# A change to a kernel

A Trainium2 kernel in Tile. Each change is traced through the code before it is run; then its result is given, and at the end why.

## The inputs

From the reference program:

~~~python
D_MODEL = 1024
BATCH = 1
SEQ = 2048
DEPTH = 1
CHUNK = 64
D_MIX = D_MODEL
HEAD_DIM = 64
ATT_WIDTH = 3 * D_MIX // 8
ATT_HEADS = ATT_WIDTH // HEAD_DIM
ATT_PAST_CHUNKS = 8
ATT_BAND = (ATT_PAST_CHUNKS + 1) * CHUNK
REL_CLIP = 128
ML_WIDTH = 3 * D_MIX // 8
ML_HEADS = ML_WIDTH // HEAD_DIM
CONV_WIDTH = 4
GLA_WIDTH = D_MIX - ATT_WIDTH - ML_WIDTH
GLA_HEADS = 4
GLA_DV = GLA_WIDTH // GLA_HEADS
GLA_DK = GLA_DV // 2
GLA_KW = GLA_HEADS * GLA_DK
GLA_RANK = 16
GLA_TAU = 16.0
IN_SPLITS = (ATT_WIDTH, ATT_WIDTH, ATT_WIDTH, ATT_WIDTH,
             ML_WIDTH, ML_WIDTH, ML_WIDTH, ML_WIDTH, ML_HEADS, ML_HEADS, ML_WIDTH,
             GLA_KW, GLA_KW, GLA_WIDTH, GLA_RANK, GLA_WIDTH)
D_IN = sum(IN_SPLITS)
EPS = 1e-6
NEG = -1e30
kernel_name = "hymba_chunk_attn_mlstm_gla_trunk"
_drawn_inputs = setup_inputs
def setup_inputs(seed: int = 0) -> dict:
    key = jax.random.key(seed)
    ks = jax.random.split(key, 12)
    f32 = jnp.float32
    x = jax.random.normal(ks[0], (BATCH, SEQ, D_MODEL), f32)
    norm_g = 1.0 + 0.1 * jax.random.normal(ks[1], (DEPTH, D_MODEL), f32)
    w_in = jax.random.normal(ks[2], (DEPTH, D_MODEL, D_IN), f32) * D_MODEL ** -0.5
    f_bias = jnp.broadcast_to(jnp.linspace(3.0, 6.0, ML_HEADS, dtype=f32), (DEPTH, ML_HEADS))
    i_bias = 0.1 * jax.random.normal(ks[3], (DEPTH, ML_HEADS), f32)
    b_gates = jnp.concatenate([i_bias, f_bias + 0.1 * jax.random.normal(ks[4], (DEPTH, ML_HEADS), f32)], axis=-1)
    conv_w = jax.random.normal(ks[5], (DEPTH, CONV_WIDTH, 2 * ML_WIDTH), f32) * CONV_WIDTH ** -0.5
    w_alpha = jax.random.normal(ks[6], (DEPTH, GLA_RANK, GLA_KW), f32) * GLA_RANK ** -0.5
    b_alpha = 0.1 * jax.random.normal(ks[7], (DEPTH, GLA_KW), f32)
    rel_bias = 0.1 * jax.random.normal(ks[8], (DEPTH, ATT_HEADS, 2 * REL_CLIP + 1), f32)
    ml_norm_g = 1.0 + 0.1 * jax.random.normal(ks[9], (DEPTH, ML_WIDTH), f32)
    gla_norm_g = 1.0 + 0.1 * jax.random.normal(ks[10], (DEPTH, GLA_WIDTH), f32)
    k_out, k_fin = jax.random.split(ks[11])
    w_out = jax.random.normal(k_out, (DEPTH, D_MIX, D_MODEL), f32) * D_MIX ** -0.5
    final_g = 1.0 + 0.1 * jax.random.normal(k_fin, (D_MODEL,), f32)
    return {"x": x, "norm_g": norm_g, "w_in": w_in, "b_gates": b_gates, "conv_w": conv_w,
            "w_alpha": w_alpha, "b_alpha": b_alpha, "rel_bias": rel_bias, "ml_norm_g": ml_norm_g,
            "gla_norm_g": gla_norm_g, "w_out": w_out, "final_g": final_g}
def setup_inputs(seed=0):
    import zlib
    import numpy as np
    out = dict(_drawn_inputs(seed))
    spreads = {}
    factors = {'b_alpha': 4.268, 'rel_bias': 22.3, 'ml_norm_g': 3.071}
    for name, (base, spread) in spreads.items():
        noise = np.random.default_rng([zlib.crc32(name.encode()), seed]).standard_normal(out[name].shape)
        drawn = base * np.exp(spread * noise) if base else spread * noise
        out[name] = __import__('jax').numpy.asarray(drawn.astype(out[name].dtype))
    for name, factor in factors.items():
        out[name] = (out[name] * factor).astype(out[name].dtype)
    return out
~~~

## The kernel

This version passes the check below. Parts that the changes do not touch are left out, as marked.

~~~python
from contextlib import ExitStack
import concourse.bass as bass
import concourse.tile as tile
from concourse import mybir
from concourse.masks import make_identity
from concourse._compat import with_exitstack
FP32 = mybir.dt.float32
FR = mybir.dt.float32r
AF = mybir.ActivationFunctionType
ALU = mybir.AluOpType
AX = mybir.AxisListType
PSUM = bass.MemoryType.PSUM
DRAM = bass.MemoryType.DRAM
P = 128
D = 1024
KT = D // P
QT = 512
ST = 256
L = 128
NC = QT // L
AH, MH, GH = 6, 6, 4
EPS = 1e-6
NEG = -1e30
AHEAD = 1500
G0 = 96
class Flow:
    def __init__(self):
        self.t = 0.0
        self.chains = {}
        self.idle = []
    def start(self, name, gen):
        assert name not in self.chains, name
        self.chains[name] = [gen, self.t]
    def step(self, name):
        c = self.chains[name]
        try:
            pe, gap = next(c[0])
        except StopIteration:
            del self.chains[name]
            return
        self.t += pe
        c[1] = self.t + gap
    def piece(self, us):
        self.t += us
        for n in list(self.chains):
            if n in self.chains and self.chains[n][1] <= self.t:
                self.step(n)
    def need(self, name):
        while name in self.chains:
            n = min(self.chains, key=lambda m: self.chains[m][1])
            if self.chains[n][1] > self.t:
                self.idle.append((name, n, self.chains[n][1] - self.t))
                self.t = self.chains[n][1]
            self.step(n)
    finish = need
def run_all(gen):
    for _ in gen:
        pass
def merge(a, b, na, nb):
    acc = 0
    live = True
# ... lines 62 to 76 left out
def spread(a, na, b, nb):
    run_all(merge(a, b, na, nb))
def f32(ap):
    return ap.bitcast(FP32)
@with_exitstack
def trunk_kernel(ctx: ExitStack, tc: tile.TileContext, xT, x, w_f, w_t, w_o, w_gates, norm_g, conv_w,
                 gate_sel, one_row, bias, ml_g, gla_g, final_g, out):
    nc = tc.nc
    S = x.shape[0]
    NQ = S // QT
    dram = ctx.enter_context(tc.tile_pool(name="dram", bufs=1, space=DRAM))
    const = ctx.enter_context(tc.tile_pool(name="const", bufs=1))
    q_d = dram.tile([AH // 2, 2, P, S], FP32, name="q_d")
    k_d = dram.tile([AH, 2, 64, S], FP32, name="k_d")
    v_d = dram.tile([AH, S, P], FP32, name="v_d")
    ga_d = dram.tile([P, 3, S], FP32, name="ga_d")
    y_d = dram.tile([NQ, P, KT, QT], FP32, name="y_d")
    ident = const.tile([P, P], FP32, name="ident")
    make_identity(nc, ident)
    ones = const.tile([P, P], FP32, name="ones")
    nc.vector.memset(ones, 1.0)
    mhalf = const.tile([P, 16], FP32, name="mhalf")
    nc.vector.memset(mhalf, -0.5)
    turn = {"n": 0}
    def other():
        turn["n"] += 1
        return nc.gpsimd if turn["n"] % 3 == 0 else nc.vector
    ctx.enter_context(tc.manual_schedule(engines={mybir.EngineType.PE}))
    flow = Flow()
    psum_i = ctx.enter_context(tc.tile_pool(name="psum_i", bufs=2, space=PSUM))
    pg_ = ctx.enter_context(ExitStack())
    wring = pg_.enter_context(tc.tile_pool(name="wring", bufs=5))
    wraws = pg_.enter_context(tc.tile_pool(name="wraws", bufs=2))
    xs = pg_.enter_context(tc.tile_pool(name="xs", bufs=KT))
    ev = pg_.enter_context(tc.tile_pool(name="ev", bufs=2))
    with ExitStack() as pa_:
        psum = pa_.enter_context(tc.tile_pool(name="psum", bufs=1, space=PSUM))
        xraws = pa_.enter_context(tc.tile_pool(name="xraws", bufs=4, side="right"))
        gpool = pa_.enter_context(tc.tile_pool(name="gpool", bufs=5, side="right"))
        big = pa_.enter_context(tc.tile_pool(name="big", bufs=2, side="right"))
        one = pa_.enter_context(tc.tile_pool(name="one", bufs=1, side="right"))
        def bank(tag, n=1):
            return (psum_i if tag == "ip" else psum).tile([P, 512], FP32, name=tag, bufs=n)
# ... lines 120 to 122 left out
        def d_tile():
            return big.tile([P, 6, L], FP32, name="dd", bufs=1)
        ng = one.tile([P, KT], FP32, name="ng")
        cw = one.tile([P, 6, 4], FP32, name="cw")
        wg = one.tile([P, KT, 32], FP32, name="wg")
        nc.gpsimd.memset(wg, 0.0)
        onerow = one.tile([P, 1], FP32, name="onerow")
        gsel = one.tile([P, 2 * P], FP32, name="gsel")
        zero6 = one.tile([P, 1], FP32, name="zero6")[G0:G0 + MH]
        nc.vector.memset(zero6, 0.0)
        mlg = one.tile([P, 3], FP32, name="mlg")
        rows = one.tile([P, QT], FP32, name="rows")
        nc.gpsimd.memset(rows, 0.0)
        Cbd = one.tile([P, 3, 130], FP32, name="Cbd")
        nc.gpsimd.memset(Cbd, 0.0)
        sel = one.tile([P, 6, P], FR, name="sel")
        hl_nm = one.tile([P, QT], FR, name="hl_nm")
        hl_iw = one.tile([P, NC], FR, name="hl_iw")
# ... lines 141 to 150 left out
        cap = one.tile([P, L], FP32, name="cap")
        nc.gpsimd.memset(cap, 0.0)
        nc.gpsimd.affine_select(out=cap, in_=cap, pattern=[[1, L]], compare_op=ALU.is_ge, fill=NEG, base=0, channel_multiplier=-1)
        rst16 = one.tile([P, ST], FP32, name="rst16")
        nc.vector.memset(rst16, 1.0)
        nc.vector.memset(rst16.rearrange("p (b i) -> p b i", i=16)[:, :, 0:1], 0.0)
        hsel = one.tile([P, 4], FP32, name="hsel")
        hs4 = one.tile([P, 4, 32], FP32, name="hs4")
        nc.vector.memset(hs4, 0.0)
        msk = one.tile([P, 8, 16], FP32, name="msk")
# ... lines 161 to 170 left out
        glg = one.tile([P, 2], FP32, name="glg")
        Kt = one.tile([P, 7, P], FP32, name="Kt")
        nc.gpsimd.memset(Kt, 0.0)
        Qb = one.tile([P, 8, 4, 16], FP32, name="Qb")
        nc.gpsimd.memset(Qb, 0.0)
        NP = 4
        prd = one.tile([P, NP, ST], FP32, name="prd")
        nc.gpsimd.memset(prd, 0.0)
        st = {"zb": None, "m": zero6, "S": None, "B": None}
        def g_tile(shape):
            return gpool.tile(shape, FP32, name="g")
        def load_consts():
            nc.sync.dma_start(wg[:, :, 0:28], w_gates)
            nc.sync.dma_start(onerow, one_row)
            nc.sync.dma_start(gsel, gate_sel)
            nc.sync.dma_start(cw, conv_w)
            nc.sync.dma_start(mlg, ml_g)
            nc.vector.tensor_scalar(mlg, mlg, 0.25, None, op0=ALU.mult)
            nc.sync.dma_start(glg, gla_g)
            nc.vector.tensor_scalar(glg, glg, 0.5, None, op0=ALU.mult)
        def load_w(src, k):
            w = wring.tile([P, 2 * D], FR, name="w").rearrange("p (k l n) -> p k l n", k=k, l=2)
            with tc.high_priority(offset=AHEAD):
                raw = wraws.tile([P, D], FP32, name="wraw")
                nc.sync.dma_start(raw, src)
                rv = raw.rearrange("p (k n) -> p k n", k=k)
                nc.scalar.copy(w[:, :, 0, :], rv)
                other().tensor_tensor(w[:, :, 1, :], rv, f32(w[:, :, 0, :]), op=ALU.subtract)
            return w
        def proj_g(name, X, out_, per):
            w = load_w(w_f[_F.index(name)], KT)
            ps = bank("ip", 2)
            for k in range(KT):
                nc.tensor.matmul(ps, w[:, k, 0, :], X[k][:, 0, :], start=(k == 0), stop=False)
                nc.tensor.matmul(ps, w[:, k, 0, :], X[k][:, 1, :], start=False, stop=False)
                nc.tensor.matmul(ps, w[:, k, 1, :], X[k][:, 0, :], start=False, stop=(k == KT - 1))
                if k % per == per - 1:
                    yield
            out_.append(ps)
        def proj_f(name, X):
            out_ = []
            for _ in proj_g(name, X, out_, 4):
                flow.piece(12 * 0.227)
            return out_[0]
# ... lines 215 to 228 left out
        def log_sigmoid(pairs):
            for dst, src, ab in pairs:
                nc.scalar.activation(ab, src, AF.Abs)
                nc.vector.tensor_scalar(dst, src, 0.0, None, op0=ALU.min)
                nc.scalar.activation(ab, ab, AF.Exp, scale=-1.0)
            for dst, src, ab in pairs:
                nc.scalar.activation(ab, ab, AF.Ln, bias=1.0)
                nc.vector.tensor_tensor(dst, dst, ab, op=ALU.subtract)
        def prep_x(q):
            t0 = q * QT
            rs = big.tile([P, NC], FP32, name="rs")
            for tt in range(NC):
                xt = xraws.tile([P, D], FP32, name="xraw")
# ... lines 242 to 249 left out
        def prep(q, R, dg):
# ... lines 251 to 258 left out
            for g in range(4):
                raw = xraws.tile([P, 2, QT], FP32, name="xraw")
# ... lines 261 to 277 left out
        def split_x(raws):
            X = []
            with tc.high_priority(offset=AHEAD):
                for g in range(4):
                    for j in range(2):
                        xk = xs.tile([P, 2, QT], FR, name="x")
                        nc.scalar.copy(xk[:, 0, :], raws[g][:, j, :])
                        other().tensor_tensor(xk[:, 1, :], raws[g][:, j, :], f32(xk[:, 0, :]), op=ALU.subtract)
                        X.append(xk)
            return X
        def gates(q, g1, R):
# ... lines 289 to 298 left out
            ls = big.tile([P, QT], FP32, name="ls", bufs=1)
# ... lines 300 to 323 left out
            ml = big.tile([P, 1], FP32, name="ml")[G0:G0 + MH]
# ... lines 325 to 333 left out
            rt = big.tile([P, NC, 4, 2, 3], FP32, name="rt")
# ... lines 335 to 342 left out
            iwl = big.tile([P, MH, NC], FP32, name="iwl")
# ... lines 344 to 346 left out
        def sig_tile(ps):
            th = ev.tile([P, QT], FP32, name="e")
            with tc.high_priority(offset=AHEAD):
                nc.scalar.activation(th, ps, AF.Tanh, scale=0.5)
            return th
        def silu_tile(ps):
            th = sig_tile(ps)
            with tc.high_priority(offset=AHEAD):
                nc.vector.scalar_tensor_tensor(th, th, 1.0, ps, op0=ALU.add, op1=ALU.mult)
            return th
        def proj_v(X):
            vg = big.tile([P, NC, 256], FP32, name="vg", bufs=1)
            vs = []
            def evac1(tt, ps):
                v = ev.tile([P, AH, 2, 64], FR, name="hl")
                v5 = v.rearrange("p (a b) l d -> p a b l d", b=2)
                pv4 = ps[:, 0:384].rearrange("p (a b d) -> p a b d", b=2, d=64)
                nc.scalar.copy(vg[:, tt, P:2 * P], ps[:, 384:512])
                for b in range(2):
                    nc.scalar.copy(v5[:, :, b, b, :], pv4[:, :, b, :])
                    nc.vector.tensor_tensor(v5[:, :, b, 1 - b, :], pv4[:, :, b, :], f32(v5[:, :, b, b, :]), op=ALU.subtract)
                t0 = st["q"] * QT + tt * P
                nc.sync.dma_start(v_d[:, t0:t0 + P, :].rearrange("h t d -> t h d"), f32(v).rearrange("p h l d -> p h (l d)"))
            def evac0(tt, ps):
                v = big.tile([P, 6, 65], FP32, name="v", bufs=NC)
                vs.append(v)
                nc.scalar.activation(v[:, :, 0:64], ps[:, 0:384].rearrange("p (h d) -> p h d", h=6), AF.Copy, scale=1.0 / 32)
                nc.gpsimd.memset(v[:, :, 64:65], 1.0 / 32)
                nc.scalar.copy(vg[:, tt, 0:P], ps[:, 384:512])
            proj_t(0, X, evac0)
            yield vs, vg
            proj_t(1, X, evac1)
            yield
        def proj_z(X):
            z = big.tile([P, 2, QT], FP32, name="zg", bufs=1)
            pq = proj_f("gq", X)
            with tc.high_priority(offset=AHEAD):
                nc.scalar.activation(z[:, 0, :], pq, AF.Copy, scale=32.0 ** -0.5)
            pk = proj_f("gk", X)
            with tc.high_priority(offset=AHEAD):
                nc.scalar.copy(z[:, 1, :], pk)
            return z
        def proj_gg(X):
            gg = big.tile([P, 2, QT], FP32, name="gg", bufs=1)
            for b in range(2):
                ps = proj_f(f"gg{b}", X)
                th = silu_tile(ps)
                nc.gpsimd.tensor_scalar(gg[:, b, :], th, glg[:, b:b + 1], None, op0=ALU.mult)
            return gg
        def proj_m(X):
            qk = big.tile([P, 6, QT], FP32, name="qk", bufs=1)
            tail = big.tile([P, 6, 3], FP32, name="tail")
            for b in range(6):
                ps = proj_f(("mq" if b < 3 else "mk") + str(b % 3), X)
                zb = big.tile([P, 3 + QT], FP32, name="u", bufs=1)
                with tc.high_priority(offset=AHEAD):
                    nc.scalar.copy(zb[:, 3:], ps)
                if st["zb"] is None:
                    nc.gpsimd.memset(zb[:, 0:3], 0.0)
                else:
                    nc.gpsimd.tensor_copy(zb[:, 0:3], st["zb"][:, b, :])
                nc.gpsimd.tensor_copy(tail[:, b, :], zb[:, QT:QT + 3])
                acc = qk[:, b, :]
                nc.scalar.activation(acc, zb[:, 0:QT], AF.Copy, scale=cw[:, b, 0:1])
                for i in range(1, 4):
                    nc.vector.scalar_tensor_tensor(acc, zb[:, i:i + QT], cw[:, b, i:i + 1], acc, op0=ALU.mult, op1=ALU.add)
                th = ev.tile([P, QT], FP32, name="e")
                nc.scalar.activation(th, acc, AF.Tanh, scale=0.5)
                nc.vector.scalar_tensor_tensor(acc, th, 1.0, acc, op0=ALU.add, op1=ALU.mult)
            st["zb"] = tail
            return qk
        def proj_gm(X):
            gm = big.tile([P, 3, QT], FP32, name="gm", bufs=1)
            for a in range(3):
                th = sig_tile(proj_f(f"mo{a}", X))
                nc.gpsimd.tensor_scalar(th, th, 1.0, mlg[:, a:a + 1], op0=ALU.add, op1=ALU.mult)
                sl = silu_tile(proj_f(f"mg{a}", X))
                nc.gpsimd.tensor_tensor(gm[:, a, :], th, sl, op=ALU.mult)
            return gm
        def att_in(q, X, b, ps):
# ... lines 427 to 431 left out
            hl = ev.tile([P, 2, QT], FR, name="hl")
            scl = 0.125 if b < 3 else 1.0
            with tc.high_priority(offset=AHEAD):
                nc.scalar.activation(hl[:, 0, :], ps, AF.Copy, scale=scl)
                nc.vector.scalar_tensor_tensor(hl[:, 1, :], ps, scl, f32(hl[:, 0, :]), op0=ALU.mult, op1=ALU.subtract)
            if b < 3:
                nc.sync.dma_start(q_d[b, :, :, t0:t0 + QT].rearrange("l d t -> d l t"), f32(hl))
            else:
                for h in range(2):
                    nc.sync.dma_start(k_d[2 * (b - 3) + h, :, :, t0:t0 + QT].rearrange("l d t -> d l t"),
                                      f32(hl[64 * h:64 * h + 64]))
        A_TILES = [f"a{c}{i}" for c in "qkg" for i in range(3)]
        kept = []
        def proj_a(q, X):
            for b, name in enumerate(A_TILES):
                if q == NQ - 1 and (kept or not flow.chains):
                    kept.append((b, name))
                    continue
                att_in(q, X, b, proj_f(name, X))
        def proj_kept(X):
            for b, name in kept:
                out_ = []
                yield from proj_g(name, X, out_, 1)
                att_in(NQ - 1, X, b, out_[0])
        def m_tile(shape):
            return big.tile(shape, FP32, name="m", bufs=3)
        def mlstm_out(q, hf, cs, R):
            while "gm" not in R:
                yield 0.0, 1.0
            gm = R["gm"]
            ht_ps = bank("mt")
            for p in range(3):
                nc.tensor.transpose(out=ht_ps[:, p * P:(p + 1) * P], in_=hf[:, p * P:(p + 1) * P], identity=ident)
            hbt = m_tile([P, 3, P])
            nc.vector.tensor_tensor(hbt, ht_ps[:, 0:384].rearrange("p (a t) -> p a t", a=3), gm[:, :, cs], op=ALU.mult)
            nc.sync.dma_start(y_d[q, :, 3:6, cs], hbt)
            yield 0.35, 1.0
        def held_out(q, held, R):
            for c in range(NC - 1):
                while len(held) <= c:
                    yield 0.0, 1.0
                while flow.t < held[c][2]:
                    yield 0.0, held[c][2] - flow.t
                yield from mlstm_out(q, *held[c][0:2], R)
        def mlstm(q, qk, vs, R, held=None):
            rt, iwl = R["rt"], R["iwl"]
            for c in range(NC):
# ... lines 479 to 482 left out
                C = Cbd
                dd = d_tile()
                dps = [bank("s", 2) for _ in range(2)]
                for h in range(6):
                    nc.tensor.matmul(dps[h % 2][:, (h // 2) * L:(h // 2 + 1) * L], sel[:, h, :], hl_nm[:, cs], start=True, stop=True)
                for h in range(6):
                    e = 3 * (h % 2) + h // 2
                    nc.vector.scalar_tensor_tensor(dd[:, e, :], dps[h % 2][:, (h // 2) * L:(h // 2 + 1) * L], rt[:, c, 0, e:e + 1], cap,
                                                   op0=ALU.add, op1=ALU.min)
                nc.scalar.activation(dd, dd, AF.Exp)
                yield 0.7, 7.0 if c == 0 else 4.5
                sps = [bank("s", 2) for _ in range(2)]
                for h in range(6):
                    r = slice(64 * (h % 2), 64 * (h % 2) + 64)
                    nc.tensor.matmul(sps[h % 2][:, (h // 2) * L:(h // 2 + 1) * L], qk[r, 3 + h // 2, cs], qk[r, h // 2, cs],
                                     start=True, stop=True)
                kt_ps = bank("mt")
                for p in range(3):
                    nc.tensor.transpose(out=kt_ps[:, p * P:(p + 1) * P], in_=qk[:, 3 + p, cs], identity=ident)
                kw = m_tile([P, 6, 64])
                for b in range(2):
                    nc.vector.tensor_tensor(kw[:, 3 * b:3 * b + 3, :],
                                            kt_ps[:, :384].rearrange("p (a b d) -> p b a d", b=2, d=64)[:, b],
                                            rt[:, c, 1, 3 * b:3 * b + 3].unsqueeze(2).broadcast_to([P, 3, 64]), op=ALU.mult)
                for b in range(2):
                    sc = dd[:, 3 * b:3 * b + 3, :].rearrange("p a t -> p (a t)")
                    nc.vector.tensor_tensor(sc, sps[b][:, 0:3 * L], sc, op=ALU.mult)
                yield 1.0, 4.5
                ox = None
                if not first:
                    ox = bank("s", 2)
                    for a in range(3):
                        nc.tensor.matmul(ox[:, 130 * a:130 * a + 130], qk[:, a, cs], C[:, a, :], start=True, stop=True)
                o_ps = bank("s", 2)
                ov = o_ps[:, :390].rearrange("p (a b d) -> p b a d", a=3, b=2)
                for a in range(3):
                    for b in range(2):
                        nc.tensor.matmul(ov[:, b, a, :], dd[:, 3 * b + a, :], v[:, 2 * a + b, :], start=True, stop=True)
                if not first:
                    oc = m_tile([P, 2, 3, 65])
                    nc.vector.tensor_tensor(oc, ox[:, :390].rearrange("p (a b d) -> p b a d", a=3, b=2),
                                            rt[:, c, 3, :].rearrange("p (b a) -> p b a", b=2).unsqueeze(3).broadcast_to([P, 2, 3, 65]),
# ... lines 525 to 527 left out
                if t0 + L < S:
                    c_ps = bank("mt")
                    cv = c_ps[:, :195].rearrange("p (a d) -> p a d", a=3)
                    for h in range(6):
                        nc.tensor.matmul(cv[64 * (h % 2):64 * (h % 2) + 64, h // 2, :], kw[:, 3 * (h % 2) + h // 2, :], v[:, h, :],
                                         start=True, stop=True)
                    for b in range(2):
                        r = slice(64 * b, 64 * b + 64)
                        for a in range(3):
                            dst = C[r, a, 65 * b:65 * b + 65]
                            if first:
                                nc.vector.tensor_copy(dst, cv[r, a, :])
                            else:
                                nc.vector.scalar_tensor_tensor(dst, dst, iwl[r, 2 * a + b, c:c + 1], cv[r, a, :],
                                                               op0=ALU.mult, op1=ALU.add)
                sq = m_tile([P, 2, 3, 64])
                nc.scalar.activation(sq, ov[:, :, :, 0:64], AF.Square)
                sm = big.tile([P, 4, 2, 3], FP32, name="sm")
# ... lines 546 to 553 left out
                nc.gpsimd.tensor_tensor(sm[:, 2], sm[:, 2], mhalf[:, 0:6].rearrange("p (b a) -> p b a", b=2), op=ALU.pow)
                nc.gpsimd.tensor_tensor(sm[:, 3], sm[:, 2], sm[:, 1], op=ALU.mult)
                late_ = held is not None and c < NC - 1
                hb = g_tile([P, QT])[:, 0:384].rearrange("p (a b d) -> p a b d", a=3, b=2) if late_ else m_tile([P, 3, 2, 64])
                nc.vector.tensor_tensor(hb.rearrange("p a b d -> p b a d"), ov[:, :, :, 0:64],
                                        sm[:, 3].unsqueeze(3).broadcast_to([P, 2, 3, 64]), op=ALU.mult)
                hf = hb.rearrange("p a b d -> p (a b d)")
                if late_:
                    held.append((hf, cs, flow.t + 9.0))
                    yield 1.7, 3.0
                    continue
                yield 1.7, 9.0 if c < NC - 1 or q == NQ - 1 else 17.0
                yield from mlstm_out(q, hf, cs, R)
        def n_tile(shape, name="n"):
            return big.tile(shape, FP32, name=name, bufs=1 if name == "dr" else 2)
        b16 = lambda t: t.rearrange("p (b i) -> p b i", i=16)
        def gla_in(q, z, R, G):
            NB = ST // 16
            while "iwl" not in R:
                yield 0.0, 1.0
            prd2 = None
            if q == NQ - 1:
                prd2 = xraws.tile([P, D], FP32, name="xraw").rearrange("p (e t) -> p e t", t=ST)
            ls_all = R["ls"]
            for sub in range(2):
                ts_ = slice(sub * ST, (sub + 1) * ST)
                qq, k, ls = z[:, 0, ts_], z[:, 1, ts_], ls_all[:, ts_]
                al = one.tile([P, ST], FP32, name="al")
                nc.scalar.activation(al, ls, AF.Exp, scale=1.0 / 16)
                gk = one.tile([P, ST], FP32, name="gk")
                nc.gpsimd.tensor_copy(gk, k)
                lc = big.tile([P, ST], FP32, name="lc")
                nc.vector.tensor_tensor_scan(lc, rst16, ls, 0.0, op0=ALU.mult, op1=ALU.add)
                qt = big.tile([P, ST], FP32, name="qt")
                nc.scalar.activation(qt, lc, AF.Exp, scale=1.0 / 16)
                dl = big.tile([P, 2, 8], FP32, name="dl")
                nc.vector.tensor_copy(dl, qt.rearrange("p (c b i) -> p c b i", c=2, i=16)[:, :, :, 15])
                nc.vector.tensor_tensor(b16(lc), b16(lc)[:, :, 15:16].broadcast_to([P, NB, 16]), b16(lc), op=ALU.subtract)
                nc.scalar.activation(lc, lc, AF.Exp, scale=1.0 / 16)
                nc.vector.tensor_tensor(lc, lc, k, op=ALU.mult)
                nc.vector.tensor_tensor(qt, qq, qt, op=ALU.mult)
                Dt = big.tile([P, 2, 9, 9], FP32, name="Dt")
                nc.gpsimd.memset(Dt, 1.0)
                for i in range(1, 9):
                    nc.vector.tensor_tensor(Dt[:, :, i, 0:i], Dt[:, :, i - 1, 0:i],
                                            dl[:, :, i - 1:i].broadcast_to([P, 2, i]), op=ALU.mult)
                dr_ps = bank("pw")
                prds = [prd, prd2 or prd]
                yield 0.0, 4.0
                for c in range(16):
                    if c:
                        nc.gpsimd.tensor_tensor(b16(gk)[:, :, 0:c], b16(gk)[:, :, 0:c],
                                                b16(al)[:, :, c:c + 1].broadcast_to([P, NB, c]), op=ALU.mult)
                    pc = b16(prds[c // NP % 2][:, c % NP, :])
                    nc.gpsimd.tensor_tensor(pc[:, :, 0:c + 1], b16(gk)[:, :, 0:c + 1],
                                            b16(qq)[:, :, c:c + 1].broadcast_to([P, NB, c + 1]), op=ALU.mult)
                    if c % NP == NP - 1:
                        yield 0.0, 6.0
                        for e in range(c - NP + 1, c + 1):
                            w = 16 if e < 4 else e + 1
                            nc.tensor.matmul(b16(dr_ps[32 * (e % 4):32 * (e % 4) + 32, 0:ST])[:, :, 0:w], hs4[:, e // 4, :],
                                             b16(prds[e // NP % 2][:, e % NP, :])[:, :, 0:w], start=(e < 4), stop=(e >= 12), skip_group_check=True)
                        yield 0.35, 0.0
                dr = n_tile([P, ST], "dr")
                nc.scalar.copy(dr, dr_ps[:, 0:ST])
                G[sub] = (lc, qt, Dt, dr)
        def gla_out(q, yc, gg, ts):
            y_ps = bank("gb")
            for b in range(2):
                nc.tensor.transpose(out=y_ps[:, b * P:(b + 1) * P], in_=yc[:, b * P:(b + 1) * P], identity=ident)
            yt = n_tile([P, 2, P])
            nc.vector.tensor_tensor(yt, y_ps[:, 0:256].rearrange("p (b t) -> p b t", b=2), gg[:, :, ts], op=ALU.mult)
            nc.sync.dma_start(y_d[q, :, 6:8, ts], yt)
            yield 0.25, 0.5
        def held_gla(q, gg, held):
            for c in range(NC):
                while len(held) <= c:
                    yield 0.0, 1.0
                while flow.t < held[c][2]:
                    yield 0.0, held[c][2] - flow.t
                yield from gla_out(q, held[c][0], gg(), held[c][1])
        def gla(q, vg, gg, G, held=None):
            for sub in range(2):
                t0 = q * QT + sub * ST
                while sub not in G:
                    yield 0.0, 1.0
                yield 0.0, 2.0
# ... lines 641 to 643 left out
                for c in range(2):
                    cs = slice(c * L, (c + 1) * L)
                    q0 = one.tile([P, 8, 16], FP32, name="q0")
                    nc.vector.tensor_tensor(q0, q4[:, c], Dt[:, c, 0:8, 0:1].broadcast_to([P, 8, 16]), op=ALU.mult)
                    kd = one.tile([P, 8, 16], FP32, name="kd")
                    nc.vector.tensor_tensor(kd, ko[:, c], Dt[:, c, 8, 1:9].unsqueeze(2).broadcast_to([P, 8, 16]), op=ALU.mult)
                    v = vg[:, 2 * sub + c, :]
                    for h in range(4):
                        r = slice(32 * h, 32 * h + 32)
                        nc.scalar.copy(Qb[r][:, :, h, :], b16(qt)[r, 8 * c:8 * c + 8, :])
                    for i in range(1, 8):
                        nc.gpsimd.tensor_tensor(Kt[:, i - 1, 0:16 * i].rearrange("p (b j) -> p b j", j=16), ko[:, c, 0:i, :],
                                                Dt[:, c, i, 1:1 + i].unsqueeze(2).broadcast_to([P, i, 16]), op=ALU.mult)
                    tb = bank("gb")
                    nc.tensor.transpose(out=tb[:, 0:P], in_=dr[:, cs], identity=ident)
                    nc.tensor.transpose(out=tb[:, P:2 * P], in_=kd.rearrange("p b i -> p (b i)"), identity=ident)
                    of_ps = bank("ga")
                    for i in range(1, 8):
                        nc.tensor.matmul(of_ps[:, 64 * i:64 * i + 64], Kt[:, i - 1, :], Qb[:, i, :, :].rearrange("p h i -> p (h i)"),
                                         start=True, stop=True)
                    kdt = big.tile([P, P], FP32, name="kdt", bufs=1)
                    nc.scalar.copy(kdt, tb[:, P:2 * P])
                    at = one.tile([P, 4, 8, 16], FP32, name="at")
# ... lines 667 to 671 left out
                    nc.vector.tensor_tensor(at[:, :, 1:, :], of_ps.rearrange("p (b h i) -> p h b i", h=4, i=16)[:, :, 1:, :],
                                            at[:, :, 1:, :], op=ALU.add)
                    yield 1.2, 6.0 if held is None else 4.5
                    o_ps = bank("ga")
                    Sp = st["S"]
                    Sb = st["B"]
                    if Sb is not None:
                        nc.tensor.matmul(o_ps[:, 0:256], q0.rearrange("p b i -> p (b i)"), Sb.rearrange("p h d -> p (h d)"), start=True, stop=False)
                    for h in range(4):
                        nc.tensor.matmul(o_ps[:, 64 * h:64 * h + 64], at[:, h].rearrange("p b i -> p (b i)"),
                                         v[:, 64 * h:64 * h + 64], start=(Sb is None), stop=(Sb is None or h == 3))
                    if t0 + cs.stop < S:
                        s_ps = tb[:, 2 * P:2 * P + 64]
# ... lines 685 to 687 left out
                        Sn = big.tile([P, 64], FP32, name="Sst")
                        if Sp is None:
                            nc.vector.tensor_copy(Sn, s_ps)
                        else:
                            nc.vector.scalar_tensor_tensor(Sn, Sp, Dt[:, c, 8, 0:1], s_ps, op0=ALU.mult, op1=ALU.add)
                        Sbn = big.tile([P, 4, 64], FP32, name="Sbd")
# ... lines 694 to 698 left out
                    if held is not None:
                        if not held:
                            ocs = xraws.tile([P, D], FP32, name="xraw").rearrange("p (c h d) -> p c h d", c=NC, h=4)
# ... lines 702 to 706 left out
                    sm = big.tile([P, 4], FP32, name="sm4")
                    nc.vector.tensor_reduce(out=sm, in_=sq, axis=AX.X, op=ALU.add)
                    nc.vector.tensor_scalar(sm, sm, 1.0 / 64, EPS, op0=ALU.mult, op1=ALU.add)
                    nc.gpsimd.tensor_tensor(sm, sm, mhalf[:, 0:4], op=ALU.pow)
                    yv = sq if held is None else o4
                    nc.vector.tensor_tensor(yv, o4, sm.unsqueeze(2).broadcast_to([P, 4, 64]), op=ALU.mult)
                    yc = yv.rearrange("p h d -> p (h d)")
                    if held is not None:
                        held.append((yc, ts, flow.t + 8.0))
                        yield 1.0, 1.0
                        continue
                    yield 1.0, 9.0
                    yield from gla_out(q, yc, gg, ts)
        nc.sync.dma_start(ng, norm_g)
        R = {}
# ... lines 722 to 724 left out
        X = split_x(R["raws"])
        flow.start("gates", gates(0, R["g1"], R))
        for q in range(NQ):
            st["q"] = q
            flow.need("gla_in")
            flow.need("gla")
            if q == NQ - 1:
                z = proj_z(X)
                G, gh, mh = {}, [], []
                tail = proj_v(X)
                vs, vg = next(tail)
                flow.start("gla_in", gla_in(q, z, R, G))
                gg = proj_gg(X)
                next(tail)
                flow.start("gla", gla(q, vg, gg, G, gh))
                flow.start("gla_out", held_gla(q, lambda: gg, gh))
                flow.need("mlstm")
                qk = proj_m(X)
                flow.need("gates")
                st["per"] = 2
                M = dict(R)
                flow.start("mlstm", mlstm(q, qk, vs, M, mh))
                flow.start("mlstm_out", held_out(q, mh, M))
                M["gm"] = proj_gm(X)
                proj_a(q, X)
                break
            z = proj_z(X)
            G = {}
            tail = proj_v(X)
            vs, vg = next(tail)
            gg = proj_gg(X)
            flow.start("gla_in", gla_in(q, z, R, G))
            next(tail)
            flow.start("gla", gla(q, vg, gg, G))
            flow.need("mlstm")
            dg = prep_x(q + 1)
            qk = proj_m(X)
            flow.need("gates")
            M = dict(R)
            flow.start("mlstm", mlstm(q, qk, vs, M))
            M["gm"] = proj_gm(X)
            R = {}
# ... lines 767 to 769 left out
            X = split_x(R["raws"])
            flow.start("gates", gates(q + 1, R["g1"], R))
        for name in ("gla", "gla_out", "mlstm", "mlstm_out"):
            flow.need(name)
    with ExitStack() as pb_:
        psum = pb_.enter_context(tc.tile_pool(name="psumb", bufs=2, space=PSUM, reuse_waits="tile"))
        early = pb_.enter_context(tc.tile_pool(name="early", bufs=2, side="right", reuse_waits="tile"))
        big = pb_.enter_context(tc.tile_pool(name="bbig", bufs=2, side="right", reuse_waits="tile"))
        one = early
        NB = {"s": 2, "tp": 3, "w": 1, "ip": 2}
        def pbank(tag):
            return (psum_i if tag == "ip" else psum).tile([P, 512], FP32, name=tag, bufs=NB[tag])
        bt = one.tile([P, AH, 256], FP32, name="bt", bufs=1)
        nc.sync.dma_start(bt, bias[:, :, 0:256])
        bc = one.tile([P, AH], FP32, name="bc", bufs=1)
# ... lines 785 to 788 left out
        mz = one.tile([P, 384], mybir.dt.bfloat16, name="mz", bufs=1)
        nc.gpsimd.memset(mz, 0.0)
        nc.gpsimd.memset(mz[64:128, 0:64], NEG)
        latep = ctx.enter_context(tc.tile_pool(name="late", bufs=1, reuse_waits="tile"))
        wo = {}
        fgs = []
        ys = [big.tile([P, 2, QT], FR, name="y", bufs=6) for _ in range(6)]
        ys.append(latep.tile([P, 2, QT], FR, name="y"))
        def load_wo(Y):
            lag = []
            def put(w, raw, eng):
                lag.append((w, raw, eng))
                if len(lag) > 2:
                    split_late(*lag.pop(0))
            for n, k in enumerate((3, 4, 5, 6, 7, 0, 1, 2)):
                raw = wraws.tile([P, D], FP32, name="wraw")
                nc.sync.dma_start(raw, w_o[k])
                if n < 5:
                    w = wring.tile([P, 2 * D], FR, name="w").rearrange("p (l n) -> p l n", l=2)
                    wo[k, 0], wo[k, 1] = w[:, :, 0:512], w[:, :, 512:1024]
                    put(w, raw, other())
                else:
                    for j in range(2):
                        w = wo[k, j] = xs.tile([P, 2, 512], FR, name="x")
                        put(w, raw[:, 512 * j:512 * j + 512], other())
                yield
                if n % 2 == 0 and n < 5:
                    ks = (3 + n, 4 + n)[:2 if n < 4 else 1]
                    raw = wraws.tile([P, D], FP32, name="wraw").rearrange("p (k t) -> p k t", t=QT)[:, 0:len(ks)]
                    nc.sync.dma_start(raw, y_d[0, :, ks[0]:ks[-1] + 1, :])
# ... lines 819 to 824 left out
            for j in range(2):
                fg = ev.tile([P, QT], FP32, name="e")
                nc.sync.dma_start(fg, final_g[512 * j:512 * j + 512].partition_broadcast(P))
                fgs.append(fg)
        def split_late(w, raw, eng):
            tc.keep_in_program_order(nc.scalar.copy(w[:, 0, :], raw))
            tc.keep_in_program_order(eng.tensor_tensor(w[:, 1, :], raw, f32(w[:, 0, :]), op=ALU.subtract))
        cur = {}
        def scores(q, h, out_):
# ... lines 834 to 836 left out
            qq = early.tile([P, 2, QT], FR, name="qq")
# ... lines 838 to 841 left out
            kk = early.tile([P, 1024], FR, name="kk")
            dma.dma_start(f32(kk[:, :nk]), k_d[h, :, :, kb:kb + nk].rearrange("l d t -> (l d) t"))
            vv = big.tile([P, 8, P], FR, name="vv", bufs=3)
            dma.dma_start(f32(vv[:, :nk // P, :]), v_d[h, kb:kb + nk, :].rearrange("(b p) d -> p b d", p=P))
            pts, pair = [], []
            for tt in range(NC):
# ... lines 848 to 851 left out
                nA = max(0, n - 256)
                segs = ([(0, nA)] if nA else []) + [(nA, n - nA)]
                sps = [pbank("s") for _ in segs]
                for sp, (c0, cn) in zip(sps, segs):
                    for l in range(2):
                        nc.tensor.matmul(sp[:, :cn], qq[:, l, tt * P:(tt + 1) * P], kk[:, ko + c0:ko + c0 + cn],
                                         start=(l == 0), stop=(l == 1))
                    if sp is not sps[-1]:
                        yield
                if q == 0:
                    if tt < 2:
                        pair.append(big.tile([P, 640], FP32, name="pt", bufs=8))
                    pt = pair[(0, 1, 1, 0)[tt]]
                    pt = pt[:, (512, 384, 0, 0)[tt]:][:, 0:n]
                else:
                    pt = big.tile([P, 640], FP32, name="pt", bufs=8)
                sm = big.tile([P, 4], FP32, name="sm", bufs=8)
                init = -NEG
                for a, (sp, (c0, cn)) in enumerate(zip(sps, segs)):
                    last = a == len(segs) - 1
                    in1 = bt[:, h, 256 - cn:256] if last else mz[:, 384 - cn:384]
                    nc.vector.tensor_tensor_reduce(out=pt[:, c0:c0 + cn], in0=sp[:, :cn], in1=in1, scale=-1.0, scalar=init,
                                                   op0=ALU.add, op1=ALU.min, accum_out=sm[:, a:a + 1])
# ... lines 875 to 881 left out
        def y_tile(q, k):
            if len(ys) == 7 and (k == 7 or k < 3 and q == 1):
                ys.extend(ev.tile([P, 2, QT], FR, name="hl") for _ in range(2))
            if len(ys) == 9 and k < 3 and q == 1:
                ys.extend(xs.tile([P, 2, QT], FR, name="x") for _ in range(2))
            if k >= 3:
                return ys[(0, 1, 2, 6, 7)[k - 3]]
            return ys[3 + k if q % 2 == 0 else 8 + k]
        def split_y(src, q, k):
            yk = y_tile(q, k)
            nc.scalar.copy(yk[:, 0, :], src)
            nc.gpsimd.tensor_tensor(yk[:, 1, :], src, f32(yk[:, 0, :]), op=ALU.subtract)
            return yk
        def mix(q, h, Y, vv, pts, nkb):
            mr = slice(64 * (h % 2), 64 * (h % 2) + 64)
            cr = slice(64 - 64 * (h % 2), 128 - 64 * (h % 2))
            if h % 2 == 0:
                cur["cc"] = big.tile([P, QT], FP32, name="cc")
                cur["gt"] = big.tile([P, QT], FP32, name="gt")
# ... lines 901 to 919 left out
            def turn_(pr, pp, g, pk, last):
# ... lines 921 to 927 left out
                ph = big.tile([P, 512], FR, name="ph", bufs=3)
                pl = big.tile([P, 512], FR, name="pl", bufs=3)
# ... lines 930 to 960 left out
        def two(a, b):
            yield from a
            yield from b
        def attention0(Y, nxt):
            done = []
            for h in range(AH):
                b = mix(0, h - 2, Y, *done[h - 2]) if h >= 2 else None
                yield from merge(scores(0, h, done), b, 6, 6)
            yield from merge(scores(1, 0, nxt), two(mix(0, AH - 2, Y, *done[AH - 2]), mix(0, AH - 1, Y, *done[AH - 1])), 8, 12)
        def attention(q, Y, done):
            for h in range(len(done), AH + 1):
                a = scores(q, h, done) if h < AH else None
                b = mix(q, h - 1, Y, *done[h - 1]) if h else None
                yield from merge(a, b, 8, 14)
        def out_mm(q, Y):
            for tt in range(NC):
                t = slice(tt * P, (tt + 1) * P)
                ts_ = slice(q * QT + tt * P, q * QT + (tt + 1) * P)
                xr = latep.tile([P, D], FP32, name="xr", bufs=2)
                nc.sync.dma_start(xr, x[ts_, :])
                sm = big.tile([P, 4], FP32, name="sm4")
                for j in range(2):
# ... lines 983 to 991 left out
                    jk = latep.tile([P, 512], FP32, name="jk")
# ... lines 993 to 1004 left out
        def load_y(q, Y, k):
            raw = wraws.tile([P, D], FP32, name="wraw")[:, 0:QT]
            nc.sync.dma_start(raw, y_d[q, :, k, :])
            Y[k] = split_y(raw, q, k)
        YN = 4 * 2 * KT
        YA = {}
# ... lines 1011 to 1018 left out
        for q in range(1, NQ):
            YB = {}
# ... lines 1021 to 1023 left out
            YA = YB
# ... lines 1025 to 1027 left out
_SPLIT = [384] * 8 + [6, 6, 384, 128, 128, 256, 16, 256]
_NAMES = ["aq", "ak", "av", "ag", "mq", "mk", "mv", "mo", "mi", "mf", "mg", "gq", "gk", "gv", "ga", "gg"]
_F = ([f"mq{i}" for i in range(3)] + [f"mk{i}" for i in range(3)] + ["gq", "gk"] + [f"aq{i}" for i in range(3)]
      + [f"ak{i}" for i in range(3)] + [f"ag{i}" for i in range(3)] + [f"mo{i}" for i in range(3)]
      + [f"mg{i}" for i in range(3)] + [f"gg{i}" for i in range(2)])
def _layout(inputs):
# ... lines 1034 to 1036 left out
    S = x.shape[0]
# ... lines 1038 to 1042 left out
    def blk_f(m):
        return m.reshape(KT, P, P).transpose(1, 0, 2).reshape(P, KT * P)
    def blk_t(m):
        return m.reshape(4, 2, P, 512).transpose(0, 2, 1, 3).reshape(4, P, 2 * 512)
    cat = lambda *n: np.concatenate([col[i] for i in n], 1)
    def etile(n):
        if n in ("gq", "gk"):
            return col[n]
        i = int(n[2])
        return col[n[:2]][:, i * P:(i + 1) * P]
# ... lines 1053 to 1082 left out
def _build(nc, arrays, S):
    h = {n: nc.dram_tensor(f"in_{n}", v.shape, mybir.dt.from_np(v.dtype), kind="ExternalInput").ap() for n, v in arrays.items()}
    out = nc.dram_tensor("out_0", (S, D), FP32, kind="ExternalOutput").ap()
    with tile.TileContext(nc, schedule_with_timeline_sim=True) as tc:
        trunk_kernel(tc, h["xT"], h["x"], h["w_f"], h["w_t"], h["w_o"], h["w_gates"], h["norm_g"], h["conv_w"],
                     h["gate_sel"], h["one_row"], h["bias"], h["ml_g"], h["gla_g"], h["final_g"], out)
def kernel(**inputs):
    import concourse.bacc as _bacc
    from concourse.bass_utils import run_bass_kernel_spmd as _run
    arrays = _layout(inputs)
    S = arrays["x"].shape[0]
    nc = _bacc.Bacc("TRN2", target_bir_lowering=False, num_devices=1)
    _build(nc, arrays, S)
    r = _run(nc, [{f"in_{n}": v for n, v in arrays.items()}], core_ids=[0])
    return r.results[0]["out_0"].reshape(1, S, D)
~~~

## The check

Each version is built for the chip and then run in the instruction-level simulator with its race detector on. The run must end, and the outputs must be finite and agree with the reference within bounds. A version can fail by a data race, a semaphore race, a deadlock, NaN or inf, wrong values, a read of memory that it has not written, or a refusal by the build. The simulator fills memory that was never written with NaN and refuses most reads of bytes that still belong to an earlier tile. Tile gives a tile its slot at its first write; tiles of one tag take their slots in the order in which the code first writes them, while other ready work may be reordered; a deadlock over slots is found when the kernel is built.

## Change 1, to the kernel above

~~~diff
--- before.py
+++ after.py
@@ -490,7 +490,7 @@
                     nc.vector.scalar_tensor_tensor(dd[:, e, :], dps[h % 2][:, (h // 2) * L:(h // 2 + 1) * L], rt[:, c, 0, e:e + 1], cap,
                                                    op0=ALU.add, op1=ALU.min)
                 nc.scalar.activation(dd, dd, AF.Exp)
-                yield 0.7, 7.0 if c == 0 else 4.5
+                yield 0.7, 3.5 if held is not None else 7.0 if c == 0 else 4.5
                 sps = [bank("s", 2) for _ in range(2)]
                 for h in range(6):
                     r = slice(64 * (h % 2), 64 * (h % 2) + 64)
@@ -507,7 +507,7 @@
                 for b in range(2):
                     sc = dd[:, 3 * b:3 * b + 3, :].rearrange("p a t -> p (a t)")
                     nc.vector.tensor_tensor(sc, sps[b][:, 0:3 * L], sc, op=ALU.mult)
-                yield 1.0, 4.5
+                yield 1.0, 4.0 if held is not None else 4.5
                 ox = None
                 if not first:
                     ox = bank("s", 2)
@@ -560,7 +560,7 @@
                 hf = hb.rearrange("p a b d -> p (a b d)")
                 if late_:
                     held.append((hf, cs, flow.t + 9.0))
-                    yield 1.7, 3.0
+                    yield 1.7, 1.5
                     continue
                 yield 1.7, 9.0 if c < NC - 1 or q == NQ - 1 else 17.0
                 yield from mlstm_out(q, hf, cs, R)
@@ -734,10 +734,6 @@
                 tail = proj_v(X)
                 vs, vg = next(tail)
                 flow.start("gla_in", gla_in(q, z, R, G))
-                gg = proj_gg(X)
-                next(tail)
-                flow.start("gla", gla(q, vg, gg, G, gh))
-                flow.start("gla_out", held_gla(q, lambda: gg, gh))
                 flow.need("mlstm")
                 qk = proj_m(X)
                 flow.need("gates")
@@ -745,6 +741,10 @@
                 M = dict(R)
                 flow.start("mlstm", mlstm(q, qk, vs, M, mh))
                 flow.start("mlstm_out", held_out(q, mh, M))
+                gg = proj_gg(X)
+                next(tail)
+                flow.start("gla", gla(q, vg, gg, G, gh))
+                flow.start("gla_out", held_gla(q, lambda: gg, gh))
                 M["gm"] = proj_gm(X)
                 proj_a(q, X)
                 break
~~~

### Trace

1. Hunks in order.
 - Hunks 1–3: for `held` runs only, the `mlstm` gaps become 3.5, 4.0 and 1.5. They change emission times only.
 - Hunk 4 removes `proj_gg`, `next(tail)` and the starts of `gla` and `gla_out` from before `proj_m`.
 - Hunk 5 puts them after the starts of `mlstm` and `mlstm_out`. Touched, among others: tags `gg`, `e`, `hl`, `w`, `ip`, `vg`, `dr`, `gb`, and the order of `flow.chains`. No shape changes.

2. Names and data. `mlstm` takes `vs`, which the first `next(tail)` returned. The upper half of `vg` is written by `evac1` in the second `next(tail)`, still ahead of `flow.start("gla", ...)`. `gg` is bound before `lambda: gg` is called. `M["gm"]` is still set after `proj_gm`, and both consumers poll `"gm" not in R`. No unwritten read appears.

3. Can `gg` or `gm` overwrite old data? Each has one buffer. The earlier `gla` and `mlstm` were drained by `flow.need`, and Tile makes the new first write wait for release. `e` holds at most `th` and `sl` together, two slots. These close.

4. Tag `dr`, one buffer. `gla_in` may now emit the second `nc.scalar.copy(dr, ...)` before `gla` reads the first `dr`. Does a cycle form? Only PE is in manual order. The copy sits on ScalarE, nothing PE emits before the first `dr` transpose needs the second `dr`, and other ScalarE work may pass it. No cycle here.

5. Tag `m`, three buffers: the last chunk's `hb` may stay open across its yield while held outputs take `hbt`. One slot is pinned and the rest circulate. The `s` and `mt` tiles are each written and read within one step, so no other chain gets between. `g` holds three late `hb` tiles among five slots.

6. Tag `gb`, one bank. `tb = bank("gb")` is written by two transposes, then comes `yield 1.2, ... 4.5`. After it, `s_ps = tb[:, 2 * P:2 * P + 64]` is used and VectorE reads it. So `tb` lives across the yield when `t0 + cs.stop < S`: chunks 0, 1, 2 (chunk 2: 1792+128 = 1920 < 2048). Meanwhile `gla_out` does `y_ps = bank("gb")` and transposes on PE, from another chain. Does timing keep it outside?

7. Let a be the time of chunk 0's second half. It appends ready time a+8 and yields `1.0, 1.0`: time a+1, due a+2. Pieces are 12*0.227 = 2.724. With no other chain adding time, chunk 1's first half falls at T2 = a+3.724, time becomes a+4.924, and the second half is due at T2+5.7 = a+9.424. The next piece is a+7.648 (neither due), then a+10.372: `gla` is earlier in the dict than `gla_out`, so `tb` finishes first. Safe, by 0.352.

8. Now `mlstm` adds time. Before the change `gla` started ahead of `proj_m` (six tiles, about 33), and `mlstm` started only after it, so chunk 1 could pass with no `mlstm` step beside it. After the change `mlstm` starts first, then about 11 for `proj_gg` plus the `proj_t` pass, then `gla`. Its gaps 3.5, 4.0, 1.5 round to 2, 2, 1 pieces, with 0.7, 1.0, 1.7 added: about 17 per chunk, near 68 for four. The `gla` start falls roughly at the midpoint, in `proj_gm`.

9. While `mlstm` runs, any two consecutive pieces contain one of its steps. Take one of 1.0 in the third piece: time a+7.648 becomes a+8.648. `mlstm` now precedes `gla` in `flow.chains`, so in that same loop `gla` (due 9.424) is skipped and `gla_out` (due 8) runs. Take 0.7 in the second piece instead: T2 = a+4.424, next piece a+8.348, `gla` due a+10.124, `gla_out` due. Again `y_ps` is emitted between `tb`'s transposes and its `s_ps` use.

10. Chunk 2 against output 1: if `G[1]` is already there, `gla` passes its poll and the 2.0 yield. Its first half is then about a+6.4 and its second due about a+12.1, while output 1 is due at a+8. That also lands inside. Moving `gla` later gives `gla_in` a lead, so this is more likely than before. Chunk 3 skips `s_ps` and is safe.

11. Consequence. `y_ps` needs the only `gb` slot, held by `tb` until VectorE reads `s_ps`. That read needs the state product into `s_ps` (its lines 685–687 are left out, but PE alone can form it from `kdt` and `v`), emitted later on PE. PE keeps program order under `manual_schedule`, so the `y_ps` transpose blocks it for ever. The build should find this cycle.

12. Weighing: data names and the other rings hold. The `gb` interleaving is the fault, met at build time. Uncertainty lies in unprinted `proj_t` pieces, `gates` times and the exact phase. The forecast is a slot deadlock.

Verdict before the run: it deadlocks (chance of passing: 22 in 100).

### Result

The version deadlocked.

~~~text
DeadlockException: Deadlock detected!
Tile q0_7793 (needed by I-7794, InstTensorTensor from kernel.py::647) is waiting for a slot of tag 'q0' (without tag= or offset=, a tile's tag is its name) of pool 'one' (bufs=1); all of that tag's slots are held by q0_7629.
Tile kd_7902 (needed by I-7903, InstTensorTensor from kernel.py::649) is waiting for a slot of tag 'kd' (without tag= or offset=, a tile's tag is its name) of pool 'one' (bufs=1); all of that tag's slots are held by kd_7795.
Tile gb_7675 (needed by I-7676, InstMatmult from kernel.py::623) is waiting for a slot of tag 'gb' (without tag= or offset=, a tile's tag is its name) of pool 'psum' (bufs=1); all of that tag's slots are held by gb_7644.
Tile w_8054 (needed by I-8057, InstTensorCopy from kernel.py::197) is waiting for a slot of tag 'w' (without tag= or offset=, a tile's tag is its name) of pool 'wring' (bufs=5); all of that tag's slots are held by w_7684, w_7775, w_7848, w_7938, w_8013.
Tile wraw_8242 (needed by I-8243, InstDMACopy from kernel.py::195) is waiting for a slot of tag 'wraw' (without tag= or offset=, a tile's tag is its name) of pool 'wraws' (bufs=2); all of that tag's slots are held by wraw_8055, wraw_8133.
If the tiles on a line above must be live at the same time, raise bufs= for their tag or give some of them another tag.
  line 1095, in kernel: _build(nc, arrays, S)
  line 1086, in _build: with tile.TileContext(nc, schedule_with_timeline_sim=True) as tc:
~~~

## Trying a fix

Steps 6, 9 and 11 found this fault: the `gla_out` transpose (`kernel.py::623`) waits for `gb_7675` while `tb`, here `gb_7644`, holds the only slot. A repair can keep `gla_out` from being emitted inside `tb`'s yield; another bank would need PSUM space.

~~~diff
--- before.py
+++ after.py
@@ -177,5 +177,5 @@
         prd = one.tile([P, NP, ST], FP32, name="prd")
         nc.gpsimd.memset(prd, 0.0)
-        st = {"zb": None, "m": zero6, "S": None, "B": None}
+        st = {"zb": None, "m": zero6, "S": None, "B": None, "tb": False}
         def g_tile(shape):
             return gpool.tile(shape, FP32, name="g")
@@ -632,4 +632,6 @@
                 while flow.t < held[c][2]:
                     yield 0.0, held[c][2] - flow.t
+                while st["tb"]:
+                    yield 0.0, 1.0
                 yield from gla_out(q, held[c][0], gg(), held[c][1])
         def gla(q, vg, gg, G, held=None):
@@ -672,5 +674,7 @@
                     nc.vector.tensor_tensor(at[:, :, 1:, :], of_ps.rearrange("p (b h i) -> p h b i", h=4, i=16)[:, :, 1:, :],
                                             at[:, :, 1:, :], op=ALU.add)
+                    st["tb"] = True
                     yield 1.2, 6.0 if held is None else 4.5
+                    st["tb"] = False
                     o_ps = bank("ga")
                     Sp = st["S"]
~~~

The flag is up exactly while `gla` is suspended with `tb` open, and `held_gla` tests it with no yield before `y_ps` is emitted, so the state product always precedes the transpose on PE. No tile is added. The poll cannot block `gla`, whose due time still comes. Left over: `gla_out` may end later and alter `kept`, and the message may have hidden another ring fault of the new order, though the `dr`, `m` and `s` rings appear sound. Chance of passing: 83 in 100.

The patched version passed the check.

The run confirms that keeping `y_ps` out of `tb`'s yield removes the deadlock; the patched version was not run on a chip. The patch cures the fault for the check. That the state product directly follows the yield rests on lines 685–687, which are left out. The flag also holds `gla_out` back during chunk 3, where no `s_ps` use follows, so that overlap is given up. "another bank would need PSUM space" fits a new tag or a second `gb` buffer: the existing `mt` tag needs none, and its printed tiles close within one step.

## Why change 1 failed

The rule comes from the code and the build's message: on an engine in `manual_schedule`, a first write that waits for a slot, because all slots of its tag are held, must not stand ahead of an instruction of that engine on which the release of that slot depends. The same `gb` lines stood in the passing kernel, where a separate `gla_out` chain already ran in the last quarter; only the `Flow` timing kept its output outside `tb`'s yield.

On a chip. The build stops while the instructions are being ordered, so no program exists and nothing reaches a chip.

The trace in hindsight. The trace's forecast was right, by the real cause; steps 6, 9 and 11 decided it.

Step 8 says the `gla` start falls "in `proj_gm`"; that holds for the chain's first step, which the first piece of `proj_gm` runs, while the call `flow.start("gla", ...)` stands before `M["gm"] = proj_gm(X)`.

Step 9 says "any two consecutive pieces contain one of its steps"; the last chunk yields `1.7, 9.0`, which takes four pieces of 2.724. Its two cases recount correctly: 8.648 against due times 8 and 9.424, and 8.348 against 8 and 10.124.

Step 10's times recount too (first half at a+6.448, due a+12.148), but the ids likely point to chunk 1, so the failing run does not show that second place. The patched version covers it with the same flag.

Step 8's phase rested on the left-out `proj_t`, and step 11 on the unprinted state product.

To carry over. When a change moves the start or the gaps of interleaved generator chains on an engine kept in program order, list each tile that lives across a `yield` and check whether another chain can there put on that engine a first write for which the tag has no free slot, ahead of what the tile's release needs. An order that holds only by a margin of emission time must be recomputed with every chain that now runs beside it.
